# A change to a kernel

A Trainium2 kernel in Tile. Each change is traced through the code before it is run; then its result is given, and at the end why.

## The inputs

From the reference program:

~~~python
D_MODEL = 1024
BATCH = 1
SEQ = 512
DEPTH = 2
RET_HEADS = 4
RET_DK = 128
RET_DV = 256
RET_QK = RET_HEADS * RET_DK
RET_V = RET_HEADS * RET_DV
RET_CHUNK = 128
ROPE_BASE = 10000.0
SB_HEADS = 8
SB_DH = 64
SB_W = SB_HEADS * SB_DH
SB_BLOCK = 128
FF = ((8 * D_MODEL + 3 * 256 - 1) // (3 * 256)) * 256
NORM_EPS = 1e-6
IN_SPLITS = (RET_QK, RET_QK, RET_V, RET_V, SB_W, SB_W, SB_W, D_MODEL, D_MODEL)
IN_COLS = sum(IN_SPLITS)
kernel_name = "hybrid_retention_stickbreaking_gated"
_drawn_inputs = setup_inputs
def setup_inputs(seed: int = 0) -> dict:
    key = jax.random.key(seed)
    ks = jax.random.split(key, 10)
    f32 = jnp.float32
    def w(k, shape, fan_in):
        return jax.random.normal(k, shape, f32) * (fan_in ** -0.5)
    return {
        "x": jax.random.normal(ks[0], (BATCH, SEQ, D_MODEL), f32),
        "norm_mix": 1.0 + 0.02 * jax.random.normal(ks[1], (DEPTH, D_MODEL), f32),
        "w_in": w(ks[2], (DEPTH, D_MODEL, IN_COLS), D_MODEL),
        "w_ret_o": w(ks[3], (DEPTH, RET_V, D_MODEL), RET_V),
        "w_sb_o": w(ks[4], (DEPTH, SB_W, D_MODEL), SB_W),
        "w_out": w(ks[5], (DEPTH, D_MODEL, D_MODEL), D_MODEL),
        "norm_ffn": 1.0 + 0.02 * jax.random.normal(ks[6], (DEPTH, D_MODEL), f32),
        "w_gate_up": w(ks[7], (DEPTH, D_MODEL, 2 * FF), D_MODEL),
        "w_down": w(ks[8], (DEPTH, FF, D_MODEL), FF),
        "norm_final": 1.0 + 0.02 * jax.random.normal(ks[9], (D_MODEL,), f32),
    }
def setup_inputs(seed=0):
    import zlib
    import numpy as np
    out = dict(_drawn_inputs(seed))
    spreads = {}
    factors = {'norm_ffn': 2.759, 'norm_final': 2.853}
    for name, (base, spread) in spreads.items():
        noise = np.random.default_rng([zlib.crc32(name.encode()), seed]).standard_normal(out[name].shape)
        drawn = base * np.exp(spread * noise) if base else spread * noise
        out[name] = __import__('jax').numpy.asarray(drawn.astype(out[name].dtype))
    for name, factor in factors.items():
        out[name] = (out[name] * factor).astype(out[name].dtype)
    return out
~~~

## The kernel

This version passes the check below.

~~~python
from contextlib import ExitStack
import numpy as np
import concourse.bass as bass
import concourse.tile as tile
from concourse import mybir
from concourse._compat import with_exitstack
F32 = mybir.dt.float32
F32R = mybir.dt.float32r
I32 = mybir.dt.int32
BF16 = mybir.dt.bfloat16
AF = mybir.ActivationFunctionType
ALU = mybir.AluOpType
P = 128
D = 1024
T = 512
L = 2
KC = D // P
NT = T // P
RH, DK, DV = 4, 128, 256
SH, SD = 8, 64
FF = 2816
NF = FF // P
EPS = 1e-6
NEG = -1e30
ORDER = "S0 A0 B0 C0 S1 T0 U0+A1 V0+B1 C1 S2 T1 U1+A2 V1+B2 C2 S3 T2 U2+A3 V2+B3 C3 -0 T3 U3 V3"
WARM = 8
DOWN = [(0, 8), (8, 15), (15, 22)]
class Trunk:
    def __init__(self, ctx, tc):
        self.tc, self.nc = tc, tc.nc
        pool = lambda name, bufs, **k: ctx.enter_context(tc.tile_pool(name=name, bufs=bufs, **k))
        self.const = pool("const", 1)
        self.wp = pool("wp", 3)
        self.low = pool("low", 33)
        self.rawp = pool("rawp", 3)
        self.res = pool("res", 1)
        self.sm = pool("sm", 2)
        self.slots = pool("slots", 39)
        self.psg = pool("psg", 4, space=bass.MemoryType.PSUM)
        self.psa = pool("psa", 4, space=bass.MemoryType.PSUM)
    def unit(self, src, n=1024):
        nc = self.nc
        raw = self.rawp.tile([P, 1024], F32, name="raw", tag="raw")
        with self.tc.issue_after(self.last_load):
            nc.sync.dma_start(out=raw[:, :n], in_=src)
        hi = self.wp.tile([P, 1024], F32R, name="whi", tag="whi")
        self.last_hi = nc.scalar.activation(hi[:, :n], raw[:, :n], AF.Copy).ins
        lo = self.wp.tile([P, 1024], F32R, name="wlo", tag="wlo")
        nc.vector.tensor_tensor(out=lo[:, :n], in0=raw[:, :n], in1=hi[:, :n], op=ALU.subtract)
        return hi, lo
    def slot(self, name, dt=F32, low=False):
        return (self.low if low else self.slots).tile([P, T], dt, name=name, tag="low" if low else "slot")
    def bank(self):
        return self.psg.tile([P, T], F32, name="g", tag="g")
    def abank(self):
        return self.psa.tile([P, T], F32, name="a", tag="a")
    def mm3(self, out, ah, al, bh, bl, start, stop):
        mm = self.nc.tensor.matmul
        mm(out, lhsT=ah, rhs=bh, start=start, stop=False)
        mm(out, lhsT=ah, rhs=bl, start=False, stop=False)
        self.last_mm = mm(out, lhsT=al, rhs=bh, start=False, stop=stop).ins
    def feature_tile(self, src, xs, ps=None, first=True, last=True, off=0):
        n = len(xs)
        hi, lo = self.unit(src, n * P) if not isinstance(src, tuple) else src
        if ps is None:
            ps = self.bank()
        for c, (xh, xl) in enumerate(xs):
            s = slice(off + c * P, off + (c + 1) * P)
            self.mm3(ps, hi[:, s], lo[:, s], xh, xl, first and c == 0, last and c == n - 1)
        return ps
    def token_tiles(self, srcs, xs, beside):
        ps = [self.bank() for _ in range(NT)]
        for u, src in enumerate(srcs):
            hi, lo = self.unit(src)
            for t in range(NT):
                for c in range(2):
                    xh, xl = xs[2 * u + c]
                    ts, s = slice(t * P, (t + 1) * P), slice(c * T, (c + 1) * T)
                    first, last = u == 0 and c == 0, u == KC // 2 - 1 and c == 1
                    self.mm3_swapped(ps[t], xh[:, ts], xl[:, ts], hi[:, s], lo[:, s], first, last)
            if u < len(srcs) - 1:
                beside()
        return ps
    def mm3_swapped(self, out, ah, al, bh, bl, start, stop):
        mm = self.nc.tensor.matmul
        mm(out, lhsT=ah, rhs=bh, start=start, stop=False)
        mm(out, lhsT=al, rhs=bh, start=False, stop=False)
        mm(out, lhsT=ah, rhs=bl, start=False, stop=stop)
    def rsqrt(self, v, new, on_act=False):
        nc = self.nc
        a, y = new("rs_a"), new("rs_y")
        yi = y.bitcast(I32)
        nc.vector.tensor_single_scalar(out=yi, in_=v.bitcast(I32), scalar=1, op=ALU.logical_shift_right)
        nc.vector.tensor_scalar(out=yi, in0=yi, scalar1=-1, scalar2=0x5F3759DF, op0=ALU.mult, op1=ALU.add)
        for _ in range(3):
            if on_act:
                nc.scalar.activation(a, y, AF.Square)
            else:
                nc.vector.tensor_tensor(out=a, in0=y, in1=y, op=ALU.mult)
            nc.vector.scalar_tensor_tensor(out=a, in0=a, scalar=-0.5, in1=v, op0=ALU.mult, op1=ALU.mult)
            nc.vector.scalar_tensor_tensor(out=y, in0=a, scalar=1.5, in1=y, op0=ALU.add, op1=ALU.mult)
        return y
    def rms_rows(self, acc, width, on_act=True):
        ps = self.abank()
        for i, part in enumerate(self.split(acc, "acc")):
            self.nc.tensor.matmul(ps, lhsT=self.onesr, rhs=part, start=i == 0, stop=i == 1)
        v = self.slot("rs_v")
        self.nc.vector.tensor_scalar(out=v, in0=ps, scalar1=1.0 / width, scalar2=EPS, op0=ALU.mult, op1=ALU.add)
        return self.rsqrt(v, self.slot, on_act)
    def rms_tokens(self, accs, width, ts=range(NT)):
        n = len(ts)
        ps = self.bank()
        for j, t in enumerate(ts):
            for i, acc in enumerate(accs):
                self.nc.tensor.matmul(ps[:, j : j + 1], lhsT=acc[:, t * P : (t + 1) * P], rhs=self.ones[:, 0:1], start=i == 0, stop=i == len(accs) - 1)
        nc, new = self.nc, lambda name: self.sm.tile([P, NT], F32, name=name, tag=name)[:, :n]
        v, r, a, y = new("rs_v"), new("rs_r"), new("rs_a"), new("rs_y")
        nc.scalar.activation(r, ps[:, :n], AF.Sqrt, bias=self.eps, scale=1.0 / width)
        nc.vector.tensor_scalar(out=v, in0=ps[:, :n], scalar1=1.0 / width, scalar2=EPS, op0=ALU.mult, op1=ALU.add)
        nc.vector.reciprocal(y, r)
        nc.vector.tensor_tensor(out=a, in0=y, in1=y, op=ALU.mult)
        nc.vector.scalar_tensor_tensor(out=a, in0=a, scalar=-0.5, in1=v, op0=ALU.mult, op1=ALU.mult)
        nc.vector.scalar_tensor_tensor(out=y, in0=a, scalar=1.5, in1=y, op0=ALU.add, op1=ALU.mult)
        return y
    def start_norm(self, which):
        self.norm_col = which
        self.acc = None
        self.xs = []
    def feed(self, c, square=True, keep=lambda ins: ins):
        nc, x, g = self.nc, self.x[c], self.norms[:, self.norm_col * KC + c : self.norm_col * KC + c + 1]
        xh = self.slot("xh", F32R, True)
        self.last_feed = keep(nc.scalar.activation(xh, x, AF.Copy, scale=g)).ins
        xl = self.slot("xl", F32R, True)
        keep(nc.vector.scalar_tensor_tensor(out=xl, in0=x, scalar=g, in1=xh, op0=ALU.mult, op1=ALU.subtract))
        self.xs.append((xh, xl))
        if square:
            self.square(c)
    def load_start(self, xT, norms, wq):
        nc, keep = self.nc, self.tc.keep_in_program_order
        keep(nc.scalar.preload_act_table_set("natural_log_exp_and_others"))
        z, ps = self.sm.tile([P, T], BF16, name="zeros", tag="zeros", bufs=1), self.abank()
        nc.vector.memset(z, 0.0)
        for _ in range(WARM):
            nc.tensor.matmul(ps, lhsT=z[:, :P], rhs=z, start=True, stop=True)
        def load(t, src):
            self.last_load = keep(nc.sync.dma_start(out=t, in_=src)).ins
        def part(c, lo, hi):
            raw, (h, l), s = raws[c], self.first[c], slice(lo, hi)
            load(raw[:, s], wq[c][:, s])
            keep(nc.scalar.activation(h[:, s], raw[:, s], AF.Copy))
            keep(nc.vector.tensor_tensor(out=l[:, s], in0=raw[:, s], in1=h[:, s], op=ALU.subtract))
        self.first = [(self.slot("whi", F32R), self.slot("wlo", F32R)) for _ in range(KC)]
        raws = [self.slot("raw") for _ in range(KC)]
        self.start_norm(0)
        nc.scalar.dma_start(out=self.norms, in_=norms)
        part(0, 0, P)
        for c in range(KC):
            load(self.x[c], xT[c * P : (c + 1) * P, :])
            self.feed(c, square=False, keep=keep)
            if c == 0:
                part(0, P, T)
            if c < KC - 1:
                part(c + 1, 0, T)
        with self.tc.issue_after(self.last_feed):
            for c in range(KC):
                self.square(c)
    def first_tiles(self):
        ps = [self.bank() for _ in range(4)]
        for c, ((xh, xl), (hi, lo)) in enumerate(zip(self.xs, self.first)):
            for i in range(4):
                s = slice(i * P, (i + 1) * P)
                self.mm3(ps[i], hi[:, s], lo[:, s], xh, xl, c == 0, c == KC - 1)
        return ps
    def square(self, c):
        nc, x = self.nc, self.x[c]
        if self.acc is None:
            self.acc = self.sm.tile([P, T], F32, name="acc", tag="acc", bufs=1)
            nc.scalar.activation(self.acc, x, AF.Square)
        else:
            sq = self.sm.tile([P, T], F32, name="sq", tag="sq", bufs=2) if self.norm_col else self.slot("sq")
            self.last_square = nc.scalar.activation(sq, x, AF.Square).ins
            nc.gpsimd.tensor_tensor(out=self.acc, in0=self.acc, in1=sq, op=ALU.add)
    def split(self, src, name, low=False):
        nc = self.nc
        h, l = self.slot(name + "_h", F32R, low), self.slot(name + "_l", F32R, low)
        nc.scalar.activation(h, src, AF.Copy)
        nc.vector.tensor_tensor(out=l, in0=src, in1=h, op=ALU.subtract)
        return h, l
    def mixer(self, wf, wt, wsb, wro, wout, tabs, dec):
        nc, xs, slot = self.nc, self.xs, self.slot
        keys = []
        if self.first:
            first, banks = [], self.first_tiles()
            units = [self.unit(wf[12 + i]) for i in range(2)]
            with self.tc.issue_after(self.last_hi), self.tc.issue_after(self.last_square):
                for ps in banks:
                    first.append(slot("sq"))
                    copy = nc.scalar.activation(first[-1], ps, AF.Copy).ins
            keys = [self.feature_tile(units[0], xs)]
            with self.tc.issue_after(copy), self.tc.issue_after(self.last_mm):
                rb = self.rms_rows(self.acc, D, on_act=False)
            keys.append(self.feature_tile(units[1], xs))
        else:
            first = [self.feature_tile(wf[8], xs)]
            rb = self.rms_rows(self.acc, D)
        def scaled(u, name, ps=None):
            ps = ps or self.feature_tile(wf[u], xs)
            t = slot(name)
            self.last_scaled = nc.vector.tensor_tensor(out=t, in0=ps, in1=rb, op=ALU.mult).ins
            return t
        s_q, s_k = [], []
        def queries():
            for i in range(4):
                ps = first[i] if i < len(first) else self.feature_tile(wf[8 + i], xs)
                t = ps if self.first else slot("sq")
                nc.vector.scalar_tensor_tensor(out=t, in0=ps, scalar=SD**-0.5, in1=rb, op0=ALU.mult, op1=ALU.mult)
                s_q.append(t)
        if not self.first:
            queries()
        for i in range(4):
            s_k.append(scaled(12 + i, "sk", keys[i] if i < len(keys) else None))
        if self.first:
            with self.tc.issue_after(self.last_scaled):
                queries()
        self.first = None
        s_v = []
        cosr, sinr = slot("cosr"), slot("sinr")
        for i, t in enumerate((cosr, sinr)):
            nc.scalar.dma_start(out=t, in_=tabs[i])
            nc.vector.tensor_tensor(out=t, in0=t, in1=rb, op=ALU.mult)
        qk = {}
        def rope(which, pr):
            u = which * 4 + pr * 2
            a = self.feature_tile(wf[u], xs)
            beside()
            b = self.feature_tile(wf[u + 1], xs)
            t = [slot("rt") for _ in range(4)]
            for ti, (s, tab) in zip(t, ((a, cosr), (b, sinr), (a, sinr), (b, cosr))):
                nc.vector.tensor_tensor(out=ti, in0=s, in1=tab, op=ALU.mult)
            for j in range(2):
                dst, s = slot("qk"), slice(64 * j, 64 * j + 64)
                nc.vector.tensor_tensor(out=dst[0:64, :], in0=t[0][s, :], in1=t[1][s, :], op=ALU.subtract)
                nc.vector.tensor_tensor(out=dst[64:128, :], in0=t[2][s, :], in1=t[3][s, :], op=ALU.add)
                qk[which, 2 * pr + j] = dst
            beside()
        vc = {}
        def values(half):
            ps = self.token_tiles([wt[half * 4 + i] for i in range(4)], xs, beside)
            for t in range(NT):
                v, (h, l) = slot("v"), (slot("vc_h", F32R, True), slot("vc_l", F32R, True))
                vc[t, half] = h, l
                for j in range(2):
                    c = slice(j * DV, (j + 1) * DV)
                    s = self.sm.tile([P, 1], F32, name="vs", tag="vs")
                    nc.scalar.activation(v[:, c], ps[t][:, c], AF.Copy, scale=ytok[:, t : t + 1], accum_out=s)
                    m = self.sm.tile([P, 1], F32, name="vm", tag="vm")
                    nc.vector.tensor_single_scalar(out=m, in_=s, scalar=-1.0 / DV, op=ALU.mult)
                    nc.scalar.activation(h[:, c], v[:, c], AF.Identity, bias=m)
                    nc.vector.scalar_tensor_tensor(out=l[:, c], in0=v[:, c], scalar=m, in1=h[:, c], op0=ALU.add, op1=ALU.subtract)
        sbx = []
        if self.norm_col:
            self.tc.keep_in_program_order(nc.scalar.preload_act_table_set("natural_log_exp_and_others"))
        ops = {}
        def stacked(pr):
            q, k = s_q[pr], s_k[pr]
            ops[pr] = []
            for j in range(2):
                m, o = slice(64 * j, 64 * j + 64), slice(64 - 64 * j, 128 - 64 * j)
                qq, kk, kl = slot("qq", F32R), slot("kk", F32R), slot("kl", F32R)
                nc.scalar.activation(kk[m, :], k[m, :], AF.Copy)
                nc.scalar.activation(qq[m, :], q[m, :], AF.Copy)
                nc.vector.tensor_tensor(out=qq[o, :], in0=q[m, :], in1=qq[m, :], op=ALU.subtract)
                nc.scalar.activation(kk[o, :], k[m, :], AF.Copy)
                for r in (m, o):
                    nc.vector.tensor_tensor(out=kl[r, :], in0=k[m, :], in1=kk[m, :], op=ALU.subtract)
                ops[pr].append((qq, kk, kl))
        at, cx = {}, {}
        def stick_weights(pr, kind):
            for j in range(2):
                parts = {"A": [(3, 0)], "B": [(2, 0)], "C": [(1, 0), (0, 256)]}[kind]
                n = T if kind == "A" else T - P
                zb = self.abank()
                z = zb[:, :n]
                qq, kk, kl = ops[pr][j]
                for i, o in parts:
                    w, qs = (i + 1) * P, slice(i * P, (i + 1) * P)
                    u = max(w, 2 * P)
                    nc.tensor.matmul(zb[:, o : o + u], lhsT=qq[:, qs], rhs=kk[:, :u], start=True, stop=False, skip_group_check=True)
                    nc.tensor.matmul(zb[:, o : o + u], lhsT=qq[:, qs], rhs=kl[:, :u], start=False, stop=True, skip_group_check=True)
                    cx[pr, j, i] = (kind, j, o)
                w, s = slot("w")[:, :n], slot("z")[:, :n]
                nc.scalar.activation(w, z, AF.Abs)
                nc.scalar.activation(w, w, AF.Exp, scale=-1.0)
                nc.scalar.activation(w, w, AF.Ln, bias=1.0)
                nc.vector.scalar_tensor_tensor(out=w, in0=z, scalar=0.0, in1=w, op0=ALU.max, op1=ALU.add)
                for i, o in parts:
                    e = o + (i + 1) * P
                    keep = self.keep[:, T - (i + 1) * P :]
                    nc.vector.tensor_tensor_scan(out=s[:, o:e][:, ::-1], data0=keep[:, ::-1], data1=w[:, o:e][:, ::-1], initial=NEG, op0=ALU.mult, op1=ALU.subtract)
                nc.vector.tensor_tensor(out=s, in0=z, in1=s, op=ALU.add)
                self.last_exp = nc.scalar.activation(s, s, AF.Exp).ins
                at[pr, kind, j] = s
        place = {}
        def stick_turn(pr, second):
            groups = [("M", [(0, 2, 0), (1, 2, 256)]), ("L0", [(0, 1, 0), (0, 3, 384)]), ("L1", [(1, 1, 0), (1, 3, 384)]), ("K0", [(0, 0, 0)]), ("K1", [(1, 0, 0)])]
            for name, parts in groups[3:] if second else groups[:3]:
                ps, t = self.abank(), slot("at")
                for j, kb, o in parts:
                    for i in range(kb, NT):
                        kind, _, zo = cx[pr, j, i]
                        nc.tensor.transpose(out=ps[:, o + (i - kb) * P : o + (i - kb + 1) * P], in_=at[pr, kind, j][:, zo + kb * P : zo + (kb + 1) * P], identity=self.ident)
                    place[pr, j, kb] = t[:, o : o + (NT - kb) * P]
                if name[0] == "K":
                    nc.vector.tensor_copy(t, ps)
                else:
                    nc.scalar.activation(t, ps, AF.Copy)
        def stick_values(pr):
            o = self.abank()
            for kb in range(NT):
                for j in range(2):
                    h = 2 * pr + j
                    nc.tensor.matmul(o[64 * j : 64 * j + 64, kb * P :], lhsT=s_v[kb][:, h * SD : (h + 1) * SD], rhs=place[pr, j, kb], start=kb == 0, stop=kb == NT - 1)
            sbx.append(self.split(o, "sb"))
        ro, sqs = {}, []
        parts, ret = {}, {}
        def retention_split(h):
            parts[h] = [self.split(qk[i, h], "rqk") for i in range(2)]
        def retention_weights(h):
            q, k = qk[0, h], qk[1, h]
            (qh, ql), (kh, kl) = parts[h]
            at = ret[h] = []
            for j in range(NT):
                n, o = T - j * P, 0 if j < NT - 1 else P
                ps, ks = self.abank()[:, :n], slice(j * P, (j + 1) * P)
                if o:
                    nc.tensor.matmul(ps, lhsT=k[:, ks], rhs=q[:, j * P :], start=True, stop=True)
                else:
                    self.mm3(ps, kh[:, ks], kl[:, ks], qh[:, j * P :], ql[:, j * P :], True, True)
                a, ah, al = slot("sc"), slot("sc_h", F32R), slot("sc_l", F32R)
                nc.vector.tensor_tensor(out=a[:, o : o + n], in0=ps, in1=self.dec[h][:, :n], op=ALU.mult)
                if o:
                    nc.gpsimd.memset(a[:, :o], 0.0)
                ah, al, a = (t[:, : o + n] for t in (ah, al, a))
                nc.scalar.activation(ah, a, AF.Copy)
                nc.vector.tensor_tensor(out=al, in0=a, in1=ah, op=ALU.subtract)
                at.append((T - o - n, ah, al))
        def retention_values(h):
            sq2 = []
            for e in range(2):
                ps = self.abank()
                for j, (o, ah, al) in enumerate(ret[h]):
                    c = slice((h % 2) * DV + e * P, (h % 2) * DV + (e + 1) * P)
                    vh, vl = vc[j, h // 2]
                    self.mm3(ps[:, o:], vh[:, c], vl[:, c], ah, al, j == 0, j == NT - 1)
                o, s = slot("ro"), slot("rsq")
                nc.scalar.activation(o, ps, AF.Copy)
                nc.scalar.activation(s, ps, AF.Square)
                ro[2 * h + e] = o
                sq2.append(s)
            nc.gpsimd.tensor_tensor(out=sq2[0], in0=sq2[0], in1=sq2[1], op=ALU.add)
            sqs.append(sq2[0])
        def pieces():
            for steps in ORDER.split():
                for step in steps.split("+"):
                    kind, pr = step[0], int(step[1])
                    if kind == "S":
                        stacked(pr)
                    elif kind in "TU":
                        stick_turn(pr, kind == "U")
                    elif kind == "V":
                        stick_values(pr)
                    elif kind in "ABC":
                        stick_weights(pr, kind)
                yield
        ytok = self.sm.tile([P, NT], F32, name="ytok", tag="ytok")
        ps = self.abank()
        for t in range(NT):
            nc.tensor.transpose(out=ps[:, t * P : (t + 1) * P], in_=rb[:, t * P : (t + 1) * P], identity=self.ident)
        nc.vector.tensor_copy(ytok, ps[:, ::P])
        todo = pieces()
        beside = lambda: next(todo, None)
        ps = self.token_tiles([wt[8 + i] for i in range(4)], xs, beside)
        for t in range(NT):
            v = slot("sv")
            nc.scalar.activation(v, ps[t], AF.Copy, scale=ytok[:, t : t + 1])
            s_v.append(v)
        beside()
        for which in range(2):
            for pr in range(2):
                rope(which, pr)
        for half in range(2):
            values(half)
            beside()
        retention_split(0)
        self.dec = [slot("dec") for _ in range(RH)]
        for h in range(RH):
            nc.scalar.dma_start(out=self.dec[h], in_=dec[h])
        rg, rbh, retx = [], [], []
        def gate(j):
            s = slot("sig")
            with self.tc.issue_after(self.last_exp):
                nc.scalar.activation(s, rg[j], AF.Sigmoid)
            nc.vector.tensor_tensor(out=ro[j], in0=ro[j], in1=rg[j], op=ALU.mult)
            nc.vector.tensor_tensor(out=s, in0=s, in1=rbh[j // 2], op=ALU.mult)
            nc.vector.tensor_tensor(out=ro[j], in0=ro[j], in1=s, op=ALU.mult)
            retx.append(self.split(ro[j], "rt", True))
        for h in range(RH):
            rg.append(scaled(16 + 2 * h, "rg"))
            beside()
            retention_weights(h)
            if h:
                rbh.append(self.rms_rows(sqs[h - 1], DV))
            rg.append(scaled(17 + 2 * h, "rg"))
            beside()
            retention_values(h)
            if h < RH - 1:
                retention_split(h + 1)
        sbo = []
        def attention_out(i, us):
            t = scaled(32 + i, "gs")
            with self.tc.issue_after(self.last_exp):
                nc.scalar.activation(t, t, AF.Sigmoid)
            ps = self.feature_tile(us, sbx, off=(i % 2) * T)
            nc.vector.tensor_tensor(out=t, in0=ps, in1=t, op=ALU.mult)
            sbo.append(t)
        for i in range(8):
            if i % 2 == 0:
                us = self.unit(wsb[i // 2])
            attention_out(i, us)
            if i == 1:
                rbh.append(self.rms_rows(sqs[3], DV))
            gate(i)
        gr, mx = [], []
        for i in range(8):
            gr.append(scaled(24 + i, "gr"))
            nc.scalar.activation(gr[i], gr[i], AF.Sigmoid)
        for i in range(8):
            g = gr[i]
            ps = self.feature_tile(wro[i], retx)
            nc.vector.tensor_tensor(out=g, in0=ps, in1=g, op=ALU.mult)
            nc.vector.tensor_tensor(out=g, in0=g, in1=sbo[i], op=ALU.add)
            mx.append(self.split(g, "mx", True))
        for i in range(8):
            ps = self.feature_tile(wout[i], mx)
            nc.vector.tensor_tensor(out=self.x[i], in0=self.x[i], in1=ps, op=ALU.add)
            if i == 0:
                self.start_norm(self.norm_col + 1)
            self.feed(i)
    def ffn(self, wgu, wdn, last):
        nc, xs, slot = self.nc, self.xs, self.slot
        ax = []
        for f in range(NF):
            g = self.feature_tile(wgu[2 * f], xs)
            if f == 0:
                rb = self.rms_rows(self.acc, D)
            gs = slot("g")
            nc.vector.tensor_tensor(out=gs, in0=g, in1=rb, op=ALU.mult)
            nc.scalar.activation(gs, gs, AF.Silu)
            u = self.feature_tile(wgu[2 * f + 1], xs)
            us = slot("u")
            nc.vector.tensor_tensor(out=us, in0=u, in1=rb, op=ALU.mult)
            nc.vector.tensor_tensor(out=us, in0=us, in1=gs, op=ALU.mult)
            ax.append(self.split(us, "a", f < 8))
        if last:
            self.tc.keep_in_program_order(nc.scalar.preload_act_table_set("sqrt_and_others"))
        for i in range(KC - 1 if last else KC):
            ps = self.bank()
            for a, b in DOWN:
                self.feature_tile(wdn[i][:, a * P : b * P], ax[a:b], ps, a == 0, b == NF)
            nc.vector.tensor_tensor(out=self.x[i], in0=self.x[i], in1=ps, op=ALU.add)
            if i == 0:
                self.start_norm(self.norm_col + 1)
            if last:
                self.square(i)
                self.final_turn(i)
            else:
                self.feed(i)
        return ax
    def final_turn(self, c, lo=0, hi=T):
        nc = self.nc
        if c == 0:
            self.xt = [[self.slot("xt") for _ in range(2)] for _ in range(NT)]
        if c % 4 == 0:
            self.turned = [self.abank() for _ in range(NT)]
        xg = self.slot("xg")
        nc.scalar.activation(xg[:, lo:hi], self.x[c][:, lo:hi], AF.Copy, scale=self.norms[:, 4 * KC + c : 4 * KC + c + 1])
        for t in range(lo // P, hi // P):
            ps = self.turned[t]
            nc.tensor.transpose(out=ps[:, c % 4 * P : (c % 4 + 1) * P], in_=xg[:, t * P : (t + 1) * P], identity=self.ident)
            if c == 3:
                nc.vector.tensor_copy(self.xt[t][0], ps)
    def finish(self, wdn, ax, out):
        nc, c = self.nc, KC - 1
        units = [self.unit(wdn[c][:, a * P : b * P], (b - a) * P) for a, b in DOWN]
        for lo in (0, T // 2):
            hi = lo + T // 2
            ps = self.bank()[:, : T // 2]
            for (a, b), u in zip(DOWN, units):
                self.feature_tile(u, [(h[:, lo:hi], l[:, lo:hi]) for h, l in ax[a:b]], ps, a == 0, b == NF)
            x = self.x[c][:, lo:hi]
            nc.vector.tensor_tensor(out=x, in0=x, in1=ps, op=ALU.add)
            sq = self.slot("sq7")
            nc.scalar.activation(sq[:, lo:hi], x, AF.Square)
            self.final_turn(c, lo, hi)
            ts = range(lo // P, hi // P)
            y = self.rms_tokens([self.acc, sq], D, ts)
            for j, t in enumerate(ts):
                xt, rows = self.xt[t], slice(t * P, (t + 1) * P)
                nc.vector.tensor_scalar(out=xt[0], in0=xt[0], scalar1=y[:, j : j + 1], scalar2=None, op0=ALU.mult)
                nc.scalar.activation(xt[1], self.turned[t], AF.Copy, scale=y[:, j : j + 1])
                nc.sync.dma_start(out=out[rows, 0:T], in_=xt[0])
                nc.scalar.dma_start(out=out[rows, T:D], in_=xt[1])
    def run(self, xT, norms, tabs, dec, sqr, wq, wf, wt, wsb, wro, wout, wgu, wdn, out):
        nc = self.nc
        c = lambda shape, name, dt=F32: self.const.tile(shape, dt, name=name)
        self.norms = c([P, 5 * KC], "norms")
        self.x = [self.res.tile([P, T], F32, name=f"x{i}") for i in range(KC)]
        self.ident, self.ones = (c([P, P], n) for n in ("ident", "ones"))
        self.load_start(xT, norms, wq)
        for i, t in enumerate((self.ident, self.ones)):
            with self.tc.issue_after(self.last_load):
                nc.sync.dma_start(out=t, in_=sqr[i])
        self.onesr = c([P, P], "onesr", F32R)
        nc.vector.tensor_copy(self.onesr, self.ones)
        self.eps = c([P, 1], "eps")
        nc.gpsimd.memset(self.eps, EPS)
        self.keep = c([P, T], "keep", BF16)
        nc.gpsimd.memset(self.keep, 1.0)
        nc.gpsimd.affine_select(out=self.keep, in_=self.keep, pattern=[[-1, T]], base=T - P - 1, channel_multiplier=1, compare_op=ALU.not_equal, fill=0.0)
        for l in range(L):
            self.mixer(wf[l], wt[l], wsb[l], wro[l], wout[l], tabs, dec)
            ax = self.ffn(wgu[l], wdn[l], l == L - 1)
        self.finish(wdn[L - 1], ax, out)
@with_exitstack
def trunk(ctx, tc, *args):
    Trunk(ctx, tc).run(*args)
def _constants():
    half = DK // 2
    inv = np.float32(1.0) / (10000.0 ** (np.arange(half) / half)).astype(np.float32)
    ang = (inv[:, None] * np.arange(T, dtype=np.float32)[None, :]).astype(np.float64)
    tabs = np.stack([np.tile(f(ang), (2, 1)) for f in (np.cos, np.sin)])
    log_g = np.log1p(-np.exp2(-5.0 - np.arange(RH)))
    diff = np.arange(T)[None, :] - np.arange(P)[:, None]
    dec = np.exp(log_g[:, None, None] * np.maximum(diff, 0)[None]) * (diff >= 0)[None] * DK**-0.5
    sqr = np.stack([np.eye(P), np.ones((P, P))])
    return {k: np.ascontiguousarray(v.astype(np.float32)) for k, v in dict(tabs=tabs, dec=dec, sqr=sqr).items()}
def _columns(w, cols):
    k = w.shape[1] // P
    t = w[:, :, cols].reshape(L, k, P, -1, P)
    return np.ascontiguousarray(t.transpose(0, 3, 2, 1, 4)).reshape(L, -1, P, k * P)
def _rows(w, lo, n):
    t = w[:, :, lo : lo + n].reshape(L, KC // 2, 2, P, n // T, T)
    return np.ascontiguousarray(t.transpose(0, 4, 1, 3, 2, 5)).reshape(L, -1, P, 2 * T)
def kernel(**inputs):
    import concourse.bacc as bacc
    from concourse.bass_utils import run_bass_kernel_spmd
    a = {k: np.asarray(v) for k, v in inputs.items()}
    w_in, wgu = a["w_in"], a["w_gate_up"]
    rope = []
    for base in (0, RH * DK):
        for pr in range(2):
            for half in range(2):
                for h in (2 * pr, 2 * pr + 1):
                    rope += list(range(base + h * DK + half * 64, base + h * DK + half * 64 + 64))
    r = lambda lo, n: list(range(lo, lo + n))
    feat = rope + r(3072, 512) + r(3584, 512) + r(2048, 1024) + r(4608, 1024) + r(5632, 1024)
    gu = [c for f in range(NF) for base in (0, FF) for c in r(base + f * P, P)]
    norms = np.stack([a["norm_mix"][0], a["norm_ffn"][0], a["norm_mix"][1], a["norm_ffn"][1], a["norm_final"]])
    arrays = {
        "xT": np.ascontiguousarray(a["x"][0].T),
        "norms": np.ascontiguousarray(norms.reshape(5, KC, P).transpose(2, 0, 1)).reshape(P, 5 * KC),
        **_constants(),
        "wq": np.ascontiguousarray(w_in[0][:, 3072 : 3072 + T]).reshape(KC, P, T),
        "wf": _columns(w_in, feat),
        "wt": np.concatenate([_rows(w_in, 1024, 1024), _rows(w_in, 4096, 512)], 1),
        "wsb": np.ascontiguousarray(_columns(a["w_sb_o"], r(0, D)).reshape(L, 4, 2, P, T).transpose(0, 1, 3, 2, 4)).reshape(L, 4, P, 2 * T),
        "wro": _columns(a["w_ret_o"], r(0, D)),
        "wout": _columns(a["w_out"], r(0, D)),
        "wgu": _columns(wgu, gu),
        "wdn": _columns(a["w_down"], r(0, D)),
    }
    nc = bacc.Bacc("TRN2", target_bir_lowering=False, num_devices=1)
    args = [nc.dram_tensor(f"in_{k}", v.shape, F32, kind="ExternalInput").ap() for k, v in arrays.items()]
    args.append(nc.dram_tensor("out", (T, D), F32, kind="ExternalOutput").ap())
    with tile.TileContext(nc) as tc:
        trunk(tc, *args)
    res = run_bass_kernel_spmd(nc, [{f"in_{k}": v for k, v in arrays.items()}], core_ids=[0])
    return res.results[0]["out"][None]
~~~

## The check

Each version is built for the chip and then run in the instruction-level simulator with its race detector on. The run must end, and the outputs must be finite and agree with the reference within bounds. A version can fail by a data race, a semaphore race, a deadlock, NaN or inf, wrong values, a read of memory that it has not written, or a refusal by the build. The simulator fills memory that was never written with NaN and refuses most reads of bytes that still belong to an earlier tile. Tile gives a tile its slot at its first write; tiles of one tag take their slots in the order in which the code first writes them, while other ready work may be reordered; a deadlock over slots is found when the kernel is built.

## Change 1, to the kernel above

~~~diff
--- before.py
+++ after.py
@@ -24,7 +24,12 @@
 NEG = -1e30
 ORDER = "S0 A0 B0 C0 S1 T0 U0+A1 V0+B1 C1 S2 T1 U1+A2 V1+B2 C2 S3 T2 U2+A3 V2+B3 C3 -0 T3 U3 V3"
 WARM = 8
-DOWN = [(0, 8), (8, 15), (15, 22)]
+PLAIN = 5
+HALF = NF // 2
+EARLY = 7
+XLOW = 11
+A_LOW = list(range(PLAIN, HALF)) + [18, 19, 20, 21]
+L_LOW = [0, 1, 2] + A_LOW
 class Trunk:
     def __init__(self, ctx, tc):
         self.tc, self.nc = tc, tc.nc
@@ -446,36 +451,220 @@
             if i == 0:
                 self.start_norm(self.norm_col + 1)
             self.feed(i)
+    def add(self, out, a, b, op=ALU.add):
+        return self.tc.keep_in_program_order(self.nc.vector.tensor_tensor(out=out, in0=a, in1=b, op=op))
+    def act(self, out, a, f=AF.Copy):
+        return self.tc.keep_in_program_order(self.nc.scalar.activation(out, a, f))
+    def sub(self, out, a, b):
+        return self.add(out, a, b, ALU.subtract)
+    def raw_unit(self, src):
+        raw = self.rawp.tile([P, 1024], F32, name="raw", tag="raw")
+        self.nc.sync.dma_start(out=raw, in_=src)
+        return raw
+    def pair_weights(self, gate, up):
+        a, b = self.raw_unit(gate), self.raw_unit(up)
+        p, q = slice(0, T), slice(T, 2 * T)
+        wide = lambda: (self.wp.tile([P, 1024], F32R, name="whi", tag="whi"), self.wp.tile([P, 1024], F32R, name="wlo", tag="wlo"))
+        one = lambda n: (self.slot(n + "h", F32R), self.slot(n + "l", F32R))
+        w = {}
+        ah, al = wide()
+        self.act(ah, a)
+        yield w
+        s1 = self.slot("s1")
+        self.add(s1, b[:, p], b[:, q])
+        self.sub(al, a, ah)
+        w["A11"], w["A12"] = ((ah[:, s], al[:, s]) for s in (p, q))
+        h, l = w["A22"] = one("a22")
+        self.act(h, b[:, q])
+        h1, l1 = w["S1"] = one("s1")
+        self.act(h1, s1)
+        self.sub(l, b[:, q], h)
+        self.sub(b[:, p], a[:, p], b[:, p])
+        self.sub(b[:, q], a[:, p], s1)
+        bh, bl = wide()
+        self.act(bh, b)
+        self.add(a[:, q], a[:, q], b[:, q])
+        self.sub(l1, s1, h1)
+        self.sub(bl, b, bh)
+        w["S3"], w["S2"] = ((bh[:, s], bl[:, s]) for s in (p, q))
+        yield
+        h, l = w["S4"] = one("s4")
+        self.act(h, a[:, q])
+        self.sub(l, a[:, q], h)
+        yield
+    def pair_input(self, c, rb):
+        nc, tt = self.nc, self.nc.vector.tensor_tensor
+        h = T // 2
+        p, q = slice(0, h), slice(h, T)
+        b1, b2, u, v = (self.slot(n) for n in ("xn", "xn", "xu", "xv"))
+        for t, k in ((b1, c), (b2, c + 4)):
+            nc.vector.scalar_tensor_tensor(out=t, in0=self.x[k], scalar=self.norms[:, self.norm_col * KC + k : self.norm_col * KC + k + 1], in1=rb, op0=ALU.mult, op1=ALU.mult)
+        tt(out=u[:, p], in0=b1[:, q], in1=b1[:, p], op=ALU.subtract)
+        tt(out=u[:, q], in0=b2[:, q], in1=b1[:, q], op=ALU.subtract)
+        tt(out=v[:, p], in0=u[:, p], in1=b2[:, q], op=ALU.subtract)
+        tt(out=v[:, q], in0=b2[:, p], in1=v[:, p], op=ALU.add)
+        low = lambda: self.xlow.pop() if self.xlow else False
+        if c % 2 == 0:
+            l = low()
+            self.b11 = self.slot("xb_h", F32R, l), self.slot("xb_l", F32R, l)
+        s = slice(c % 2 * h, c % 2 * h + h)
+        hi, lo = (t[:, s] for t in self.b11)
+        nc.scalar.activation(hi, b1[:, p], AF.Copy)
+        tt(out=lo, in0=b1[:, p], in1=hi, op=ALU.subtract)
+        self.xf["B11"].append((hi, lo))
+        for t, names in ((b2, ("B21", "B22")), (u, ("T1", "T3")), (v, ("T2", "T4"))):
+            hi, lo = self.split(t, "xf", low())
+            for name, s in zip(names, (p, q)):
+                self.xf[name].append((hi[:, s], lo[:, s]))
+    def block(self, out, w, x, start):
+        hi, lo = w
+        for c, (xh, xl) in enumerate(self.xf[x]):
+            s = slice(c * P, (c + 1) * P)
+            for k, (l, r) in enumerate(((hi, xh), (lo, xh), (hi, xl))):
+                mm = self.nc.tensor.matmul(out, lhsT=l[:, s], rhs=r, start=start and c == 0 and k == 0, stop=c == 3 and k == 2, skip_group_check=True)
+                if c == 0 and k == 0:
+                    self.tc.keep_in_program_order(mm)
+    def activated(self, u, g, keep=lambda ins: ins):
+        f = len(self.ax)
+        a, hi = self.slot("a", F32, f in A_LOW), self.slot("a_h", F32R, f >= PLAIN)
+        keep(self.nc.vector.tensor_tensor(out=a, in0=u, in1=g, op=ALU.mult))
+        keep(self.nc.scalar.activation(hi, a, AF.Copy))
+        self.ax.append((hi, a))
+    def low_part(self, f):
+        hi, a = self.ax[f]
+        lo = self.slot("a_l", F32R, f in L_LOW)
+        self.sub(lo, a, hi)
+        self.ax[f] = hi, lo
+    def turn(self, prep=None):
+        if self.old:
+            x, zy, t, w = self.old
+            u3 = self.slot("u3")
+            self.act(u3[:, : T // 2], x[:, : T // 2])
+        first = next(prep) if prep else None
+        if self.done:
+            self.activated(*self.done, keep=self.tc.keep_in_program_order)
+        if self.old:
+            self.add(x[:, T // 2 :], zy[:, T // 2 :], u3[:, : T // 2])
+        self.open, self.old, self.done = self.old or self.open, None, None
+        return first
+    def last_products(self):
+        x, zy, t, w = self.open
+        self.block(x[:, : T // 2], w["A22"], "T4", False)
+        yield
+        self.block(zy[:, T // 2 :], w["S4"], "B22", False)
+        self.add(t, zy, t)
+        self.act(t, t, AF.Silu)
+        self.done, self.open = (x, t), None
+        yield
+    def step(self, w, prep, other=lambda: None):
+        p, q = slice(0, T // 2), slice(T // 2, T)
+        nxt = self.turn(prep)
+        behind = self.last_products() if self.open else iter(())
+        x, zy, t = self.bank(), self.abank(), self.slot("pu")
+        self.block(x[:, p], w["A11"], "B11", True)
+        self.act(t[:, p], x[:, p])
+        self.block(zy[:, p], w["A12"], "B21", True)
+        if prep:
+            next(prep)
+        else:
+            other()
+        next(behind, None)
+        self.block(x[:, p], w["S2"], "T2", False)
+        self.act(t[:, q], x[:, p])
+        self.block(zy[:, q], w["S1"], "T1", True)
+        if prep:
+            next(prep)
+        next(behind, None)
+        self.block(x[:, p], w["S3"], "T3", False)
+        self.old = x, zy, t, w
+        return nxt
     def ffn(self, wgu, wdn, last):
         nc, xs, slot = self.nc, self.xs, self.slot
-        ax = []
-        for f in range(NF):
+        self.ax, self.xf, self.xlow = [], {n: [] for n in ("B11", "B21", "B22", "T1", "T2", "T3", "T4")}, XLOW * [True]
+        self.old = self.open = self.done = None
+        weights = lambda f: self.pair_weights(wgu[2 * f], wgu[2 * f + 1])
+        for f in range(PLAIN):
             g = self.feature_tile(wgu[2 * f], xs)
             if f == 0:
                 rb = self.rms_rows(self.acc, D)
+            if f == PLAIN - 1:
+                prep = weights(PLAIN)
+                w = next(prep)
             gs = slot("g")
             nc.vector.tensor_tensor(out=gs, in0=g, in1=rb, op=ALU.mult)
             nc.scalar.activation(gs, gs, AF.Silu)
             u = self.feature_tile(wgu[2 * f + 1], xs)
+            if f == PLAIN - 1:
+                next(prep), next(prep)
             us = slot("u")
             nc.vector.tensor_tensor(out=us, in0=u, in1=rb, op=ALU.mult)
-            nc.vector.tensor_tensor(out=us, in0=us, in1=gs, op=ALU.mult)
-            ax.append(self.split(us, "a", f < 8))
+            self.activated(us, gs)
+            if f < 4:
+                self.pair_input(f, rb)
+        for half in range(2):
+            def lows():
+                self.units = self.down_units(wdn, half, 0)
+                for k in range(EARLY):
+                    self.low_part(half * HALF + k)
+            end = (HALF, NF - 1)[half]
+            for f in range(PLAIN if half == 0 else HALF + 1, end):
+                w = self.step(w, weights(f + 1))
+            self.step(w, None, lows)
+            self.turn()
+            if half == 0:
+                w = self.down(wdn, 0, range(KC), lambda: weights(HALF + 1))
         if last:
             self.tc.keep_in_program_order(nc.scalar.preload_act_table_set("sqrt_and_others"))
-        for i in range(KC - 1 if last else KC):
+        self.down(wdn, 1, range(KC - 1 if last else KC), None, last)
+    def down_units(self, wdn, half, i):
+        f0 = half * HALF
+        return [(a, b, self.unit(wdn[i][:, a * P : b * P], (b - a) * P)) for a, b in ((f0, f0 + 6), (f0 + 6, f0 + HALF))]
+    def down(self, wdn, half, tiles, weights, last=False):
+        nc, f0 = self.nc, half * HALF
+        f1 = f0 + HALF
+        for i in tiles:
             ps = self.bank()
-            for a, b in DOWN:
-                self.feature_tile(wdn[i][:, a * P : b * P], ax[a:b], ps, a == 0, b == NF)
+            units = self.down_units(wdn, half, i) if i else self.units
+            if i == 0:
+                behind = self.last_products() if half else iter(())
+                mm, where = nc.tensor.matmul, {f: (u, slice((f - a) * P, (f - a + 1) * P)) for a, b, u in units for f in range(a, b)}
+                def high(f):
+                    u, s = where[f]
+                    for k in range(2):
+                        mm(ps, lhsT=u[k][:, s], rhs=self.ax[f][0], start=f == f0 and k == 0, stop=False)
+                def low(f):
+                    u, s = where[f]
+                    mm(ps, lhsT=u[0][:, s], rhs=self.ax[f][1], start=False, stop=f == f1 - 1)
+                for f in range(f0 + EARLY, f1 - 1):
+                    self.low_part(f)
+                for f in range(f0, f1 - 1):
+                    if f in (f0 + 4, f0 + 6):
+                        next(behind, None)
+                    high(f)
+                if half:
+                    self.activated(*self.done, keep=self.tc.keep_in_program_order)
+                    self.done = None
+                for f in range(f0, f1 - 1):
+                    low(f)
+                self.low_part(f1 - 1)
+                high(f1 - 1)
+                low(f1 - 1)
+            else:
+                if weights and i == tiles[-1]:
+                    prep = weights()
+                    w = next(prep)
+                    next(prep), next(prep)
+                for a, b, u in units:
+                    self.feature_tile(u, self.ax[a:b], ps, a == f0, b == f1)
             nc.vector.tensor_tensor(out=self.x[i], in0=self.x[i], in1=ps, op=ALU.add)
-            if i == 0:
+            if half and i == 0:
                 self.start_norm(self.norm_col + 1)
-            if last:
+            if half and last:
                 self.square(i)
                 self.final_turn(i)
-            else:
+            elif half:
                 self.feed(i)
-        return ax
+        return w if weights else None
     def final_turn(self, c, lo=0, hi=T):
         nc = self.nc
         if c == 0:
@@ -489,14 +678,14 @@
             nc.tensor.transpose(out=ps[:, c % 4 * P : (c % 4 + 1) * P], in_=xg[:, t * P : (t + 1) * P], identity=self.ident)
             if c == 3:
                 nc.vector.tensor_copy(self.xt[t][0], ps)
-    def finish(self, wdn, ax, out):
+    def finish(self, wdn, out):
         nc, c = self.nc, KC - 1
-        units = [self.unit(wdn[c][:, a * P : b * P], (b - a) * P) for a, b in DOWN]
+        units = self.down_units(wdn, 1, c)
         for lo in (0, T // 2):
             hi = lo + T // 2
             ps = self.bank()[:, : T // 2]
-            for (a, b), u in zip(DOWN, units):
-                self.feature_tile(u, [(h[:, lo:hi], l[:, lo:hi]) for h, l in ax[a:b]], ps, a == 0, b == NF)
+            for a, b, u in units:
+                self.feature_tile(u, [(h[:, lo:hi], l[:, lo:hi]) for h, l in self.ax[a:b]], ps, a == HALF, b == NF)
             x = self.x[c][:, lo:hi]
             nc.vector.tensor_tensor(out=x, in0=x, in1=ps, op=ALU.add)
             sq = self.slot("sq7")
@@ -529,8 +718,8 @@
         nc.gpsimd.affine_select(out=self.keep, in_=self.keep, pattern=[[-1, T]], base=T - P - 1, channel_multiplier=1, compare_op=ALU.not_equal, fill=0.0)
         for l in range(L):
             self.mixer(wf[l], wt[l], wsb[l], wro[l], wout[l], tabs, dec)
-            ax = self.ffn(wgu[l], wdn[l], l == L - 1)
-        self.finish(wdn[L - 1], ax, out)
+            self.ffn(wgu[l], wdn[l], l == L - 1)
+        self.finish(wdn[L - 1], out)
 @with_exitstack
 def trunk(ctx, tc, *args):
     Trunk(ctx, tc).run(*args)
~~~

### Trace

1. The diff, hunk by hunk.
 - Constants: `DOWN` goes; `PLAIN = 5`, `HALF = 11`, `EARLY = 7`, `XLOW = 11`, `A_LOW` = 5..10 and 18..21, and `L_LOW` = 0, 1, 2 plus `A_LOW` arrive. The pool lines are untouched: tag "low" 33, tag "slot" 39, "whi"/"wlo"/"raw" 3 each, "g" 4, "a" 4.
 - `pair_weights`, `pair_input`: weight and input combinations, on raw, whi, wlo, slot and low tiles.
 - `block`, `turn`, `last_products`, `step`: seven block products in one "g" bank and one "a" bank.
 - `activated`, `low_part`: the FFN activations, on low or slot tiles.
 - `ffn`, `down_units`, `down`: two halves of 11 feature tiles.
 - `finish`, `run`: use `self.ax`.

2. Is the algebra right? Write A11, A12 for the two halves of the gate and A21, A22 for those of up. `s1` = A21+A22; `b[:, p]` = A11-A21 = S3; `b[:, q]` = A11-S1 = -S2; `a[:, q]` = A12-S2 = S4. For the input, `u` holds T1 and T3, `v[:, p]` = T1-B22 = -T2, and `v[:, q]` = B21-T2 = -T4. In `step`, x = A11·B11, then adds S2·T2 (two negatives), then S3·T3. `turn` makes the right half of x from S1·T1 plus that sum. `last_products` adds -A22·T4 to the left half, S4·B22 to the right of zy, and t. The gate is then t and up is x, as the Winograd form requires.

3. Do the PSUM bits survive? `block(zy[:, q], w["S1"], "T1", True)` clears the whole bank's bits after A12·B21 has finished accumulating into `zy[:, p]`. Data is kept by the Trainium skill's PSUM page, and the later S4 product adds only on columns whose bits S1 set. x is started only once, on its left half. `self.add(t, zy, t)` and the x addition each take one PSUM input, and VectorE may take one. These writes are fp32, so legal.

4. Generator trips. `pair_weights` yields three times: in `turn`, at the second `next(prep)`, and at the third. In half 0, f runs 5..10, then `step(w, None, lows)` handles 11. At step 7 `activated` appends 5; at step 11 it appends 9; the trailing `turn()` appends 10. So `ax` has 11 entries for `down(0)`. In half 1 steps 12..21 leave entries 11..20, and `down(1)` appends 21 before `low_part(21)`. Indices agree.

5. The wide tiles: at step 11, ah and bh of weight 11 fill two of three "whi" slots; the two down units take the third and the one ah leaves after A12·B21. At i = 7 of `down(0)` two units plus ah fill three, and bh waits for matmuls that do not depend on it. That closes.

6. Tag "low" while the plain tiles run. `xs` holds 16. In `pair_input`, each `low()` pop covers two tiles: c = 0 pops 4, c = 1 pops 3, c = 2 pops 4, total 11, which empties `XLOW * [True]`; c = 3 gets slot tiles. So 22 xf tiles live in "low". 16+22 = 38 > 33: is that already a deadlock? The last five of c = 2 wait for `xs`, whose last readers are the matmuls of f = 4. Those need whi, wlo, raw and a bank, not the waiting tiles. The slot tag then holds c = 2's b2, u, v (3), c = 3's four temporaries and six splits, rb, ten a/hi tiles, gs, us, and seven for weight 5: 33 of 39. That wait resolves, and `xs` is freed.

7. Tag "low" afterwards. The 22 xf tiles are read by every `block`, through step 21 in half 1, so none is freed before that. `activated` puts a in "low" for `f in A_LOW` and hi for `f >= PLAIN`. Occupancy:
 - step 7, f = 5: 24
 - step 8, f = 6: 26
 - step 9, f = 7: 28
 - step 10, f = 8: 30
 - step 11's `turn`, f = 9: 32
 Then `lows` runs in step 11: `low_part(0)` writes `a_l` in "low", because 0 is in `L_LOW`: 33. `low_part(1)` asks for number 34.

8. Can anything be freed for number 34? Candidates by reader:
 - a0, a1 are slot tiles, so their release does not help.
 - a5..a9 are freed only after `low_part(5)` onwards. Its `lo` is itself a "low" tile written later in code order, and `self.sub` is kept in program order on VectorE behind `low_part(1)`.
 - hi5..hi9 are read by every tile of `down(0)`, and each of those sums also reads the low parts not yet written.
 - `a_l` 0 is read by the same products.
 - The xf tiles need the steps 12..21 to finish. Step 13's `activated` (f = 11) needs further "low" tiles, which come after number 34 in tag order.
 Every holder therefore waits on the write of number 34 or on a later one.

9. Does a different execution order escape? The requirement itself, independent of temporaries: `down(0)` for i = 1..7 reads hi 5..10 (6) and lo of 0, 1, 2, 5..10 (9) together, while xf's 22 must be preserved for half 1. 6+9+22 = 37 against 33. Half 1 gives 22 xf + 11 hi + 4 lo = 37 as well. No reordering of ready work fits this. The slot tag's spare room is a different tag and cannot serve.

10. SBUF space: no pool has grown and the new tiles use existing tags of the same or smaller size, so no size refusal follows. Nothing in the values or bank ordering fails sooner.

11. Forecast: the algebra, bits and generators hold. The certain fault is the "low" pool: 22 input tiles, ten activation tiles and `a_l` of 0 fill its 33 slots, and `a_l` of 1 waits for a release that lies behind it. The build should find this slot cycle in layer 0, before any simulated run.

Verdict before the run: it deadlocks (chance of passing: 3 in 100).

### Result

The version deadlocked.

~~~text
DeadlockException: Deadlock detected!
Tile a_l_5215 (needed by I-5216, InstTensorTensor from kernel.py::455) is waiting for a slot of tag 'low' of pool 'low' (bufs=33); all of that tag's slots are held by a_4667, a_4794, a_4921, a_5048, a_5168, a_h_4668, a_h_4795, a_h_4922, a_h_5049, a_h_5169, a_l_5213, xb_h_4038, xb_h_4230, xb_l_4039, xb_l_4231, xf_h_4042, xf_h_4046, xf_h_4050, xf_h_4137, xf_h_4141, xf_h_4145, xf_h_4234, xf_h_4238, xf_h_4242, xf_l_4043, xf_l_4047, xf_l_4051, xf_l_4138, xf_l_4142, xf_l_4146, xf_l_4235, xf_l_4239, xf_l_4243.
Tile whi_5349 (needed by I-5350, InstActivation from kernel.py::52) is waiting for a slot of tag 'whi' (without tag= or offset=, a tile's tag is its name) of pool 'wp' (bufs=3); all of that tag's slots are held by whi_5203, whi_5209, whi_5343.
Tile raw_5435 (needed by I-5436, InstDMACopy from kernel.py::50) is waiting for a slot of tag 'raw' (without tag= or offset=, a tile's tag is its name) of pool 'rawp' (bufs=3); all of that tag's slots are held by raw_5347, raw_5388, raw_5394.
If the tiles on a line above must be live at the same time, raise bufs= for their tag or give some of them another tag.
  line 774, in kernel: with tile.TileContext(nc) as tc:
~~~

## Trying a fix

Steps 7 to 9 found this: a_l_5215 is the low part of feature 1. The 33 holders are 22 xb/xf tiles, a and a_h of features 5 to 9, and a_l_5213. A repair must cut the 22; the whi and raw lines are likely consequences.

~~~diff
--- before.py
+++ after.py
@@ -28,5 +28,5 @@
 HALF = NF // 2
 EARLY = 7
-XLOW = 11
+XLOW = 8
 A_LOW = list(range(PLAIN, HALF)) + [18, 19, 20, 21]
 L_LOW = [0, 1, 2] + A_LOW
~~~

Eight pops leave 16 input tiles in "low". At low_part(7) come six highs, four a and six lows: 32 of 33, where XLOW 9 would need 34. Half 1 peaks lower. Twelve input tiles move to "slot": with ten activation tiles, ten weight tiles, two sums and five prepared tiles, steps 6 to 10 reach exactly 39 of 39; half 1 reaches 36. Space is unchanged. The zero margin, and values never yet run, are the risks. Chance of passing: 84 in 100.

The patched version passed the check.

The pass confirms that the tags suffice and the outputs agree, layer 1 included; it was not run on a chip. The patch cures the slot cycle, changes only which tag holds six tiles, and keeps every block product. It gives up room in `slot`. Two statements need correcting. "Twelve input tiles move": six do, as six were there already. "A repair must cut the 22": shorter `A_LOW` and `L_LOW` lists are another place, untested.

## Why change 1 failed

The deciding rule comes from the message and the stated slot behaviour: a tile waits until its own tag has a free slot, whatever room another tag has. Before the change, the gate and up tiles of the FFN kept in `low` the 16 tiles of `xs` and the `a_h` and `a_l` of eight features, 32 of 33. The change keeps 22 input tiles there into half 1 beside the activations.

On a chip. The build stops while the instructions are being ordered, so no program exists and nothing reaches a chip.

The trace in hindsight. The forecast of a deadlock was right, and steps 6 to 8 decided it. The first sum of step 9, 6 + 9 + 22 = 37, also holds.

Step 9 is false where it says "Half 1 gives 22 xf + 11 hi + 4 lo = 37 as well". In `down(1)` only the T4 and B22 products remain, so at most the 12 `low` tiles split from `b2` and `v` are still needed, and `a_h` and `a_l` of 21 are written after those products. Step 7 is loose where it says that the 22 tiles are "read by every `block`": one `block` reads only the list `self.xf[x]` of its own name. Each of the 22 is still needed in half 1, so its count stands.

The pass of the patched version settles the slot room for the six moved tiles.

To carry over. When a change keeps new long-lived tiles in an existing tag, add them to the other tiles of that tag that are live at each phase, and check whether the next write is itself needed before any holder can be released. Room in another tag does not count.
